# A change to a kernel

A Trainium2 kernel in raw Bass. Each change is traced through the code before it is run; then its result is given, and at the end why.

## The inputs

From the reference program:

~~~python
D_MODEL = 2048
BATCH = 1
SEQ = 256
DEPTH = 1
CHUNK = 64
Q_BLOCK = 128
N_MIXERS = 3
RMS_EPS = 1e-6
SB_HEADS = 16
SB_HEAD_DIM = D_MODEL // SB_HEADS
HG_HEADS = 16
HG_KEY_DIM = D_MODEL // HG_HEADS
HG_VAL_DIM = D_MODEL // HG_HEADS
HG_WIDTH = HG_HEADS * HG_KEY_DIM
MLA_HEADS = 16
MLA_NOPE = 128
MLA_ROPE = 64
MLA_V = 128
MLA_Q_RANK = 768
MLA_KV_RANK = 512
ROPE_THETA = 10000.0
D_FF = 4 * D_MODEL
LEFT_CHUNKS = 8
BAND = LEFT_CHUNKS + 1
MIX_WIDTH = D_MODEL
ATTN_WIDTH = MIX_WIDTH // 2
POOL_WIDTH = MIX_WIDTH - ATTN_WIDTH
HEAD_DIM = 128
N_HEADS = ATTN_WIDTH // HEAD_DIM
REL_CLIP = 128
POOL_WINDOWS = (2, 4, 8, 16)
N_POOL_GROUPS = len(POOL_WINDOWS)
POOL_GROUP = POOL_WIDTH // N_POOL_GROUPS
IN_WIDTH = 3 * ATTN_WIDTH + POOL_WIDTH
D_FF_2 = 5632
CONV_WIDTH = 3
NORM_EPS = 1e-6
_drawn_inputs = setup_inputs
def setup_inputs(seed=0):
    out = dict(first_inputs(seed))
    for name, value in second_inputs(seed + 1).items():
        if name != "x":
            out[name + "_2"] = value
    return out
def setup_inputs(seed=0):
    import zlib
    import numpy as np
    out = dict(_drawn_inputs(seed))
    spreads = {}
    factors = {'norm_mix': 3.372,
     'norm_mlp': 2.848,
     'pre_mix_g_2': 3.315,
     'rel_bias_2': 4.647,
     'pool_scale_2': 3.78,
     'post_mix_g_2': 3.456,
     'pre_ffn_g_2': 3.311,
     'conv_b_2': 6.974,
     'post_ffn_g_2': 4.804}
    for name, (base, spread) in spreads.items():
        noise = np.random.default_rng([zlib.crc32(name.encode()), seed]).standard_normal(out[name].shape)
        drawn = base * np.exp(spread * noise) if base else spread * noise
        out[name] = __import__('jax').numpy.asarray(drawn.astype(out[name].dtype))
    for name, factor in factors.items():
        out[name] = (out[name] * factor).astype(out[name].dtype)
    return out
~~~

## The kernel

This version passes the check below. Parts that the changes do not touch are left out, as marked.

~~~python
import concourse.bass as bass
from concourse import mybir
from contextlib import ExitStack
F32 = mybir.dt.float32
F32R = mybir.dt.float32r
ALU = mybir.AluOpType
ACT = mybir.ActivationFunctionType
KT = 16
TOK = 256
STRIP = 512
NRAW = 6
NW = 5
LEAD = NW - 1
EPS = 1e-6
QSCALE = 128.0 ** -0.5
WINDOWS = (2, 4, 8, 16)
class Queue:
    def __init__(self, name, sem):
        self.name, self.sem, self.count, self.items, self.met = name, sem, 0, [], {}
    def waits(self, tokens):
        for sem, value in tokens:
            if self.met.get(sem.name, 0) < value:
                self.met[sem.name] = value
                self.items.append(lambda eng, s=sem, v=value: eng.wait_ge(s, v))
    def op(self, fn, *tokens):
        self.waits(tokens)
        self.count += 1
        self.items.append(lambda eng: fn(eng).then_inc(self.sem, 1))
        return (self.sem, self.count)
    def dma(self, out, in_, sem, total, *tokens):
        self.waits(tokens)
        self.items.append(lambda eng: eng.dma_start(out, in_).then_inc(sem, 16))
        return (sem, total)
# ... lines 34 to 36 left out
def build(nc, A, out):
    with ExitStack() as ctx:
        def sb(name, shape, dt=F32):
            return ctx.enter_context(nc.sbuf_tensor(name, shape, dt))
        def sem(name):
            return ctx.enter_context(nc.semaphore(name))
        xT = sb("xT", [128, KT, TOK])
        QK = sb("QK", [128, 4096])
        raw = sb("raw", [128, NRAW * 1024])
        Wh = sb("Wh", [128, NW, 1024], F32R)
        Wl = sb("Wl", [128, NW, 1024], F32R)
        T0 = sb("T0", [128, 4, TOK])
        T1 = sb("T1", [128, 4, TOK])
        zs = sb("zs", [128, 1536])
        E = sb("E", [128, 1536])
# ... lines 52 to 62 stand in the diff
        def area(*specs):
            with ExitStack() as phase:
                return [phase.enter_context(nc.sbuf_tensor(n, sh, dt)) for n, sh, dt in specs]
        def attention_area(n):
# ... lines 67 to 73 stand in the diff
        A2, vb2, oHL2 = attention_area(2)
        hid2, = area(("hid2", [128, 24, 2 * TOK], F32R))
        xn = QK[:, :].rearrange("p (t n) -> p t n", t=2)
        qk = QK[:, :].rearrange("p (g w h q) -> p g w h q", g=2, w=2, h=4)
        mT = QK[:, :].rearrange("p (t q) -> p t q", t=KT)
        Bt = vb2[:, :].rearrange("p (h k) -> p h k", h=8)
        vbv = {n: v[:, :].rearrange("p (j t n) -> p j t n", j=2, t=2) for n, v in ((1, vb1), (2, vb2))}
        rawv = raw[:, :].rearrange("p (s n) -> p s n", s=NRAW)
        stage = raw[:, 0:4096].rearrange("p (t n) -> p t n", t=2)
        Z3 = zs[:, :].rearrange("p (h q) -> p h q", h=4)
        E3 = E[:, :].rearrange("p (h q) -> p h q", h=4)
        Z4 = zs[:, 0:1024].rearrange("p (t q) -> p t q", t=4)
        E4 = E[:, 0:1024].rearrange("p (t q) -> p t q", t=4)
        PE = Queue("pe", sem("s_pe"))
        AC = Queue("act", sem("s_act"))
        DV = Queue("dve", sem("s_dve"))
        PO = Queue("pool", sem("s_pool"))
# ... lines 91 to 97 stand in the diff
            return q.op(lambda e: e.tensor_tensor(o, a, b, op), *w)
        def stt(o, a, s, b, op0, op1, w=()):
            return DV.op(lambda e: e.scalar_tensor_tensor(out=o, in0=a, scalar=s, in1=b, op0=op0, op1=op1), *w)
        def ts(o, a, s1, s2, op0, op1=None, w=()):
            if op1 is None:
                return DV.op(lambda e: e.tensor_scalar(o, a, s1, None, op0), *w)
            return DV.op(lambda e: e.tensor_scalar(o, a, s1, s2, op0, op1), *w)
        def mm(e, o, l, r, start, stop):
            return e.matmul(o, l, r, start=start, stop=stop, skip_group_check=True)
        def rows4(r):
            return r[:, :].unsqueeze(1).broadcast_to([128, 4, TOK])
        free = {n: [] for n in ("T0", "T1", "E", "zs", "set0", "set1", "mT", "qk0", "qk1")}
# ... lines 110 to 113 left out
        def side_set():
            return 1 - now[0], free[f"set{1 - now[0]}"]
        c_id0 = PO.op(lambda e: e.memset(ident[:, :], 0.0))
        c_tr0 = PO.op(lambda e: e.memset(tri[:, :], 1.0))
        c_one = PO.op(lambda e: e.memset(ones[:, :], 1.0))
        c_ident = PO.op(lambda e: e.affine_select(out=ident[:, :], in_=ident[:, :], compare_op=ALU.not_equal, fill=1.0,
                                                  base=0, pattern=[[-1, 128]], channel_multiplier=1), c_id0)
        c_tri = PO.op(lambda e: e.affine_select(out=tri[:, :], in_=tri[:, :], compare_op=ALU.is_ge, fill=0.0,
                                                base=0, pattern=[[-1, 128]], channel_multiplier=1), c_tr0)
        V = T1[:, :, :].rearrange("p t q -> p (t q)")
        vec = V[:, 0:640].rearrange("p (j n) -> p j n", j=5)
        x_in = A["x"]
        tx = [[SP.dma(xn[:, t, c * 1024:(c + 1) * 1024], x_in[0, t * 128:(t + 1) * 128, c * 1024:(c + 1) * 1024],
                      s_x[2 * c + t], 16) for t in range(2)] for c in range(2)]
# ... lines 128 to 134 stand in the diff
            SP.dma(vec[row:row + src.shape[0], 0, :], src, s_vec, 0)
            row += src.shape[0]
        SP.dma(vec[0:88, 1:4, :], A["conv_w_2"][0].rearrange("j (t p) -> t j p", p=128), s_vec, 0)
        SP.dma(vec[0:88, 4, :], A["conv_b_2"].rearrange("o (t p) -> (o t) p", p=128), s_vec, 0)
# ... lines 139 to 146 stand in the diff
            def f(e):
                for j in range(8):
                    for t in range(2):
                        r = tp(e, ps[s][:, j // 2, (j % 2) * 256 + t * 128:(j % 2) * 256 + t * 128 + 128],
                               xn[:, t, (half * 8 + j) * 128:(half * 8 + j + 1) * 128])
                return r
            k = PE.op(f, *w, *tx[half], c_ident)
            for c in range(2):
                a = half * 8 + 4 * c
                t = DV.op(lambda e, a=a, c=c: e.tensor_copy(xT[:, a:a + 4, :].rearrange("p t q -> p (t q)"),
                                                  ps[s][:, 2 * c:2 * c + 2, :].rearrange("p b n -> p (b n)")), k)
                t_xT[a:a + 4] = [t] * 4
            free[f"set{s}"] = [t]
# ... lines 160 to 219 stand in the diff
                t_aHL[j] = split_tile(aHL[:, j, :], xT[:, j, :], G["mix"][:, j:j + 1], [t_xT[j], t_g])
        pieces = []
        def strip(w, col, ks, mov, tok, evac, kind="T", koff=0):
            for n, kp in enumerate(ks):
                src = w[kp * 256:(kp + 1) * 256, col:col + STRIP].rearrange("(t p) n -> p t n", p=128)
                pieces.append(dict(src=src, shape=2, mov=mov, kt=2 * (kp - koff), tok=tok, kind=kind, first=n == 0,
                                   last=n == len(ks) - 1, evac=evac))
# ... lines 227 to 234 stand in the diff
            dst = T1[:, :, :] if dst is None else dst
            a = act(T0[:, :, :], ps[s][:, :, TOK:2 * TOK], w=[k, *free["T0"]])
            b = tt(DV, dst, ps[s][:, :, 0:TOK], T0[:, :, :], ALU.add, w=[a, k, *w])
            free["T0"], free[f"set{s}"] = [b], [b]
            return b
        def add_to(dst, s, k, w=()):
            a = tt(DV, dst, dst, ps[s][:, :, TOK:2 * TOK], ALU.add, w=[k, *w])
            b = tt(DV, dst, dst, ps[s][:, :, 0:TOK], ALU.add, w=[a])
            free[f"set{s}"] = [b]
            return b
        def split_block(dst, src, w, wd=()):
# ... lines 246 to 248 left out
        t_oHL = [None] * KT
        q_t, k_t, v_t, s_t, a_t = {}, {}, {}, {}, {}
        vfree, afree = {0: [], 1: []}, {0: [], 1: []}
        def evac_qk(which, g, scale, r, rtok):
            def f(s, k):
                b = common(s, k, w=free["T1"])
                c = stt(qk[:, g % 2, which, :, :], T1[:, :, :], scale, rows4(r), ALU.mult, ALU.mult,
                        w=[b, state[rtok], *free[f"qk{g % 2}"]])
                free["T1"] = [c]
                (k_t if which else q_t)[g] = c
            return f
        def evac_v(g, blk):
# ... lines 261 to 267 stand in the diff
        def keep_past(buf, w):
            for b in (0, 2):
                v = buf[:, :, b * 128:(b + 1) * 128]
                x = PO.op(lambda e, v=v: e.affine_select(out=v, in_=v, compare_op=ALU.is_gt, fill=0.0, base=0,
                                                         pattern=[[0, 4], [1, 128]], channel_multiplier=-1), *w)
# ... lines 273 to 277 left out
                def m(e):
                    for h in range(4):
                        mm(e, ps[s][:, h, 0:256], kk[:, h, 0:128], q[:, h, :], True, True)
                        r = mm(e, ps[s][:, h, 256:384], kk[:, h, 128:256], q[:, h, 128:256], True, True)
                    return r
# ... lines 283 to 292 left out
        def sb_weights(g):
            def f():
                s, w = side_set()
                dst = A1[:, g % 2, :, :]
                def m(e):
                    for h in range(4):
                        mm(e, ps[s][:, h, 0:256], tri[:, :], E3[:, h, 0:256], True, False)
                        mm(e, ps[s][:, h, 128:256], ones[:, :], E3[:, h, 256:384], False, True)
                        r = mm(e, ps[s][:, h, 256:384], tri[:, :], E3[:, h, 256:384], True, True)
                    return r
                k = PE.op(m, s_t[g], c_tri, c_one, *w)
                free["E"] = [k]
                d = tt(DV, dst, Z3, ps[s][:, :, 0:384], ALU.subtract, w=[k, *afree[g % 2]])
                free[f"set{s}"], free["zs"] = [d], [d]
                d = act(dst, dst, ACT.Exp, w=[d])
                a_t[g] = keep_past(dst, [d])
            return f
        def values(g, blk):
            def f():
                s, w = side_set()
                A_, v, oHL = (A1, vbv[1], oHL1) if blk == 1 else (A2, vbv[2], oHL2)
                def m(e):
                    for h in range(4):
                        c = slice(h * 128, (h + 1) * 128)
                        mm(e, ps[s][:, h, 0:256], v[:, g % 2, 0, c], A_[:, g % 2, h, 0:256], True, False)
                        r = mm(e, ps[s][:, h, 128:256], v[:, g % 2, 1, c], A_[:, g % 2, h, 256:384], False, True)
                    return r
                k = PE.op(m, v_t[g], a_t[g], *w)
                vfree[g % 2], afree[g % 2] = [k], [k]
                hi = act(oHL[:, 4 * g:4 * g + 4, 0:TOK], ps[s][:, :, 0:TOK], w=[k])
                lo = tt(DV, oHL[:, 4 * g:4 * g + 4, TOK:2 * TOK], ps[s][:, :, 0:TOK],
                        oHL[:, 4 * g:4 * g + 4, 0:TOK].bitcast(F32), ALU.subtract, w=[hi, k])
                free[f"set{s}"] = [hi, lo]
                t_oHL[4 * g:4 * g + 4] = [[hi, lo]] * 4
            return f
        ALL8 = list(range(8))
        w_qkv = A["sb_w_qkv"][0]
        first = {}
        for g in range(4):
            for which, name in enumerate("qk"):
                first[name, g] = strip(w_qkv, which * 2048 + g * STRIP, ALL8, aHL, t_aHL,
                                       evac_qk(which, g, 1.0 if which else QSCALE, r_a, "r1"))
            first["v", g] = strip(w_qkv, 4096 + g * STRIP, ALL8, aHL, t_aHL, evac_v(g, 1), kind="N")
# ... lines 336 to 346 stand in the diff
            after(first["v", g] + 1, sb_scores(g))
            after(first["v", g] + 6, sb_weights(g))
            after((first["q", g + 1] if g < 3 else first["o"]) + 2, values(g, 1))
        def evac_residual(s4, gain=None):
            def f(s, k):
                x4 = xT[:, 4 * s4:4 * s4 + 4, :]
                b = add_to(x4, s, k)
                if gain is None:
                    return
                def tiles(a):
# ... lines 357 to 363 stand in the diff
            return f
        for s4 in range(4):
            strip(A["sb_w_o"][0], s4 * STRIP, ALL8, oHL1, t_oHL, evac_residual(s4, "mlp"))
        t_hid = [None] * 24
        def evac_relu(t0):
            def f(s, k):
                b = common(s, k, w=free["T1"])
                c = stt(T1[:, :, :], T1[:, :, :], 0.0, rows4(r_b), ALU.max, ALU.mult, w=[b, state["r2"]])
                d = act(T0[:, :, :], T1[:, :, :], ACT.Square, w=[c, *free["T0"]])
                t = split_block(hid1[:, t0:t0 + 4, :], T0[:, :, :], [d, k])
                free["T0"], free["T1"] = t, [d]
                t_hid[t0:t0 + 4] = [t] * 4
            return f
        def load_bias(s, k):
            src = bass.AP(tensor=A["rel_rows"].tensor, offset=1, ap=[[1, 128], [385, 8], [1, 256]])
# ... lines 379 to 384 left out
            def m(e):
                for j in range(4):
                    r = mm(e, ps[s][:, j, :], tri[:, :], vb2[:, j * 512:(j + 1) * 512], True, True)
                return r
# ... lines 389 to 393 left out
        at = 0
        for c, n in enumerate((6, 5, 5)):
# ... lines 396 to 399 left out
            for s4 in range(4):
                ev = evac_residual(s4, "in2" if c == 2 else None)
                if c == 2 and s4 == 3:
                    ev = (lambda ev: lambda s, k: (ev(s, k), load_bias(s, k)))(ev)
                strip(w2, s4 * STRIP, list(range(2 * at, 2 * (at + n))), hid1, t_hid, ev, koff=2 * at)
            at += n
        def norm_x(q):
            def f():
                for j in range(4 * q, 4 * q + 4):
# ... lines 409 to 415 stand in the diff
        def evac_pool(u):
            def f(s, k):
                b = common(s, k, w=free["T1"])
                un, bufs = E4, [T1, T0]
                def windows():
                    c = tt(PO, un, T1[:, :, :], rows4(r_b), ALU.mult, w=[b, state["r4"], *free["E"]])
                    w0, src = [c, *free["T0"]], un
                    for i in range(2 * u + 2):
                        sh = 1 << i
                        a = 2 if i == 2 * u + 1 else 0
                        dst = bufs[i % 2]
                        x = tt(PO, dst[:, a:4, sh:TOK], src[:, a:4, sh:TOK], src[:, a:4, 0:TOK - sh], ALU.add, w=w0)
                        y = PO.op(lambda e, dst=dst, src=src, a=a, sh=sh: e.tensor_copy(dst[:, a:4, 0:sh], src[:, a:4, 0:sh]), *w0)
                        w0, src = [x, y], dst
                    free["T0"], free["T1"], free["E"] = w0, w0, w0
                    later(2 if u == 0 else 5, lambda: means(w0))
                def means(w0):
                    t = []
                    for j in range(2):
                        g = 2 * u + j
                        tiles = slice(2 * j, 2 * j + 2)
                        B = bufs[g % 2]
# ... lines 438 to 442 left out
                    last = []
# ... lines 444 to 452 left out
            def f(s, k):
                b = common(s, k, w=free["T1"])
                free["T1"] = []
                for m in range(4):
                    n = 4 * j + m
                    t_oHL[8 + n] = split_tile(oHL2[:, 8 + n, :], T1[:, m, :], G["pool"][:, n:n + 1], [b])
                    free["T1"] = free["T1"] + t_oHL[8 + n]
            return f
        w_in = A["w_in_2"][0]
        first2 = {}
        u0 = strip(w_in, 3072, ALL8, aHL, t_aHL, evac_pool(0))
        strip(w_in, 3072 + STRIP, ALL8, aHL, t_aHL, evac_pool(1))
        for g in range(2):
            first2["q", g] = strip(w_in, g * STRIP, ALL8, aHL, t_aHL, evac_qk(0, g, QSCALE, r_b, "r4"))
            if g == 0:
                for j in range(2):
                    src = A["pool_w_2"][0][2 * j:2 * j + 2].rearrange("g (t p) n -> p (g t) n", p=128)
                    pieces.append(dict(src=src, shape=4, mov=oHL2, kt=4 * j, tok=t_pool, kind="P", first=True, last=True,
                                       evac=evac_mix(j)))
# ... lines 472 to 479 left out
        def sm_scores(g):
            def f():
# ... lines 482 to 484 left out
                def m(e):
                    for h in range(4):
                        mm(e, ps[s][:, h, 0:128], q[:, h, 0:128], kk[:, h, 0:128], True, True)
                        r = mm(e, ps[s][:, h, 128:384], q[:, h, 128:256], kk[:, h, :], True, True)
                    return r
                k = PE.op(m, q_t[g], k_t[g], *w)
                free[f"qk{g % 2}"] = [k]
                b0 = tt(DV, Z3[:, :, 0:128], ps[s][:, :, 0:128], B4[:, :, 128:256], ALU.add, w=[k, state["bias"], *free["zs"]])
# ... lines 493 to 518 left out
        def sm_turn(g):
            def f():
                s, w = side_set()
                def m(e):
                    for h in range(4):
                        for b in range(3):
                            r = tp(e, ps[s][:, h, b * 128:(b + 1) * 128], Z3[:, h, b * 128:(b + 1) * 128])
                    return r
                k = PE.op(m, *s_t[g], c_ident, *w)
                free["zs"] = [k]
                a_t[g] = act(A2[:, g % 2, :, :], ps[s][:, :, 0:384], w=[k])
                free[f"set{s}"] = [a_t[g]]
            return f
        for g in range(2):
# ... lines 533 to 579 stand in the diff
                C, name = (E4, "E") if which else (Z4, "zs")
                n0 = which * 44 + 4 * j
                def scaled():
                    u = tt(PO, T1[:, :, :], T1[:, :, :], rows4(r_b), ALU.mult, w=[b, state["r6"]])
                    free["T1"] = [u]
                    later(1, lambda: newest(u))
# ... lines 586 to 593 left out
                last = []
# ... lines 595 to 601 left out
                def gated(c):
                    if not which:
                        state["gelu"] = act(Z4, Z4, ACT.Gelu_apprx_tanh, w=[c])
                        return
                    g = tt(PO, E4, E4, Z4, ALU.mult, w=[c, state["gelu"]])
                    free["zs"] = [g]
                    def halves():
                        t = split_block(hid2[:, t0:t0 + 4, :], E4, [g, k])
# ... lines 610 to 653 stand in the diff
                s, w = side_set()
                def m(e):
                    for t in range(2):
                        for j in range(8):
                            r = tp(e, ps[s][:, 2 * t + j // 4, (j % 4) * 128:(j % 4 + 1) * 128],
                                   xT[:, 8 * c + j, t * 128:(t + 1) * 128])
                    return r
                k = PE.op(m, *w)
                for t in range(2):
                    x = act(x3n[:, t, c * 1024:(c + 1) * 1024], ps[s][:, 2 * t:2 * t + 2, :].rearrange("p b n -> p (b n)"), w=[k])
# ... lines 664 to 669 stand in the diff
            for j in range(n):
                for which in range(2):
                    i = strip(wu, which * 5632 + (at + j) * STRIP, ALL8, aHL, t_aHL, evac_conv(at + j, which, 4 * j))
# ... lines 673 to 682 stand in the diff
        def load(i):
            if i < N:
                p = pieces[i]
                dst = rawv[:, i % NRAW, :].rearrange("p (t n) -> p t n", t=p["shape"])
                w = [t_lo[i - NRAW]] if i >= NRAW else []
                t_load[i] = SP.dma(dst, p["src"], s_raw[i % NRAW], 16 * (i // NRAW + 1), *w)
        def split(i):
            if i < N:
                w = [t_load[i]] + ([t_pe[i - NW]] if i >= NW else [])
                t_hi[i] = act(Wh[:, i % NW, :], rawv[:, i % NRAW, :], w=w)
                t_lo[i] = tt(DV, Wl[:, i % NW, :], rawv[:, i % NRAW, :], Wh[:, i % NW, :].bitcast(F32), ALU.subtract,
                             w=[t_hi[i], *w])
                load(i + NRAW)
# ... lines 696 to 701 stand in the diff
                        x = mov[:, kt + t, :]
                        for m in range(4):
                            c = slice(t * 512 + m * 128, t * 512 + (m + 1) * 128)
# ... lines 705 to 719 stand in the diff
                            for t in range(2):
                                c = slice((2 * g + t) * 256 + m * 128, (2 * g + t) * 256 + (m + 1) * 128)
                                x = mov[:, kt + 2 * g + t, :]
                                mm(e, P[:, 2 * g + m, :], wh[:, c], x, t == 0, False)
                                r = mm(e, P[:, 2 * g + m, 0:TOK], wl[:, c], x[:, 0:TOK], False, t == 1)
# ... lines 725 to 731 stand in the diff
        split(0)
        turn_x(1)
        first_tiles(4, 8)
        split(1)
        first_tiles(8, 12)
        split(2)
        first_tiles(12, KT)
        split(3)
        for g, win in enumerate(WINDOWS):
            DV.op(lambda e, g=g, win=win: e.memset(ic16[:, g, :], 1.0 / win))
            t_ms = (DV.sem, DV.count)
            for t in range(win - 1):
                t_ic = DV.op(lambda e, g=g, t=t: e.memset(ic16[:, g, t:t + 1], 1.0 / (t + 1)), t_ms)
        cur = None
        for i in range(N):
            p = pieces[i]
            place[0] = i
            split(i + LEAD)
# ... lines 750 to 772 stand in the diff
        @block.sync
        def _(eng):
            SP.replay(eng)
        @block.scalar
        def _(eng):
            AC.replay(eng)
        @block.vector
        def _(eng):
            DV.replay(eng)
        @block.gpsimd
        def _(eng):
            PO.replay(eng)
        @block.tensor
        def _(eng):
# ... lines 787 to 790 left out
def kernel(**inputs):
# ... lines 792 to 797 left out
    rows = _np.asarray(inputs["rel_bias_2"])[0, :, ::-1]
# ... lines 799 to 807 left out
~~~

## The check

Each version is built for the chip and then run in the instruction-level simulator with its race detector on. The run must end, and the outputs must be finite and agree with the reference within bounds. A version can fail by a data race, a semaphore race, a deadlock, NaN or inf, wrong values, a read of memory that it has not written, or a refusal by the build. The simulator fills memory that was never written with NaN and refuses most reads of bytes that still belong to an earlier tile.

## Change 1, to the kernel above

~~~diff
--- before.py
+++ after.py
@@ -52,11 +52,11 @@
         ident = sb("ident", [128, 128])
         tri = sb("tri", [128, 128])
         ones = sb("ones", [128, 128])
-        gains = sb("gains", [128, 136])
+        gains = sb("gains", [128, 120])
         conv = sb("conv", [128, 4, 88])
         r_a = sb("r_a", [128, TOK])
         r_b = sb("r_b", [128, TOK])
-        rs = sb("rs", [128, 12])
+        rs = sb("rs", [128, 24])
         small = sb("small", [128, 16])
         ic16 = sb("ic16", [128, 4, 16])
         ps = [ctx.enter_context(nc.psum_tensor(f"ps{i}", [128, 4, 512], F32)) for i in range(2)]
@@ -67,7 +67,7 @@
             return area((f"A{n}", [128, 2, 4, 384], F32), (f"vb{n}", [128, 4096 // 2], F32),
                         (f"oHL{n}", [128, KT, 2 * TOK], F32R))
         aHL, = area(("aHL", [128, KT, 2 * TOK], F32R))
-        x3n, yn = area(("x3n", [128, 2, 2048], F32), ("yn", [128, 2, 2048], F32))
+        x3n, g_row = area(("x3n", [128, 2, 2048], F32), ("g_row", [128, 2048], F32))
         sb("front", [128, 8192])
         A1, vb1, oHL1 = attention_area(1)
         hid1, = area(("hid1", [128, 24, 2 * TOK], F32R))
@@ -91,7 +91,7 @@
         SP = Queue("sp", None)
         s_raw = [sem(f"s_raw{i}") for i in range(NRAW)]
         s_x = [sem(f"s_x{i}") for i in range(4)]
-        s_vec, s_bt, s_out = sem("s_vec"), sem("s_bt"), sem("s_out")
+        s_vec, s_bt, s_gr, s_out = sem("s_vec"), sem("s_bt"), sem("s_gr"), sem("s_out")
         def act(o, i, f=ACT.Copy, w=(), **kw):
             return AC.op(lambda e: e.activation(o, i, f, **kw), *w)
         def tt(q, o, a, b, op, w=()):
@@ -128,7 +128,7 @@
         row = 0
         vec_loads = 0
         for name in ("norm_mix", "norm_mlp", "final_norm", "pre_mix_g_2", "post_mix_g_2", "pre_ffn_g_2",
-                     "post_ffn_g_2", "pool_scale_2"):
+                     "pool_scale_2"):
             a = A[name]
             src = a.rearrange("(t p) -> t p", p=128) if len(a.shape) == 1 else a.rearrange("o (t p) -> (o t) p", p=128)
             vec_loads += 1
@@ -139,8 +139,8 @@
         t_vec = (s_vec, 16 * (vec_loads + 2))
         def tp(e, o, i, n=128):
             return e.transpose(o, i, ident[0:n, 0:n])
-        G = {n: gains[:, 16 * j:16 * j + 16] for j, n in enumerate(("mix", "mlp", "final", "pre2", "post2", "ffn", "pffn"))}
-        G["pool"], G["in2"] = gains[:, 112:120], gains[:, 120:136]
+        G = {n: gains[:, 16 * j:16 * j + 16] for j, n in enumerate(("mix", "mlp", "final", "pre2", "post2", "ffn"))}
+        G["pool"], G["in2"] = gains[:, 96:104], gains[:, 104:120]
         t_xT = [None] * KT
         def turn_x(half):
             s, w = next_set()
@@ -160,60 +160,74 @@
         turn_x(0)
         s, w = next_set()
         def f(e, s=s):
-            tp(e, ps[s][:, 0, 0:120], vec[0:120, 0, :], 120)
+            tp(e, ps[s][:, 0, 0:104], vec[0:104, 0, :], 104)
             for j in range(4):
                 r = tp(e, ps[s][:, 1, j * 88:(j + 1) * 88], vec[0:88, 1 + j, :], 88)
             return r
         k = PE.op(f, t_vec, c_ident)
-        t_g = DV.op(lambda e, s=s: e.tensor_copy(gains[:, 0:120], ps[s][:, 0, 0:120]), k)
+        t_g = DV.op(lambda e, s=s: e.tensor_copy(gains[:, 0:104], ps[s][:, 0, 0:104]), k)
         t_cv = DV.op(lambda e, s=s: e.tensor_copy(conv[:, :, :].rearrange("p j n -> p (j n)"), ps[s][:, 1, 0:352]), k)
-        t_gG = DV.op(lambda e: e.tensor_tensor(gains[:, 120:136], gains[:, 32:48], gains[:, 48:64], ALU.mult), t_g)
+        t_gG = DV.op(lambda e: e.tensor_tensor(gains[:, 104:120], gains[:, 32:48], gains[:, 48:64], ALU.mult), t_g)
         free[f"set{s}"], free["T1"] = [t_cv], [k]
         t_aHL = [None] * KT
         def split_tile(dst, src, gain, w, wd=()):
             h = act(dst[:, 0:TOK], src, w=w, scale=gain)
             l = stt(dst[:, TOK:2 * TOK], src, gain, dst[:, 0:TOK].bitcast(F32), ALU.mult, ALU.subtract, w=[h, *w, *wd])
             return [h, l]
-        def squares(strip, src, w, q=None, odd=None):
-            q = q or PO
+        def squares(strip, src, w, odd=None):
             name, B = (odd or ("T1", T1)) if strip % 2 else ("E", E4)
             a = act(B[:, :, :], src, ACT.Square, w=[*w, *free[name]])
-            b = tt(q, B[:, 0:2, :], B[:, 0:2, :], B[:, 2:4, :], ALU.add, w=[a])
-            c = tt(q, Z4[:, strip, :], B[:, 0, :], B[:, 1, :], ALU.add, w=[b, *free["zs"]])
+            b = tt(PO, B[:, 0:2, :], B[:, 0:2, :], B[:, 2:4, :], ALU.add, w=[a])
+            if strip == 0:
+                c = tt(PO, Z4[:, 0, :], B[:, 0, :], B[:, 1, :], ALU.add, w=[b, *free["zs"]])
+            else:
+                b = tt(PO, B[:, 0, :], B[:, 0, :], B[:, 1, :], ALU.add, w=[b])
+                c = tt(PO, Z4[:, 0, :], Z4[:, 0, :], B[:, 0, :], ALU.add, w=[b, state["sum"]])
             free[name] = [c]
-            state["squared"] = a
-            return c
+            state["sum"] = c
         rc_a, rc_b = rs[:, 8:10], rs[:, 10:12]
-        def rms(parts, col, row=None, times=None):
-            s, fr = side_set()
-            def f(e):
-                for t in range(2):
-                    for j in range(4):
-                        r = mm(e, ps[s][:, 0, t:t + 1], Z4[:, j, t * 128:(t + 1) * 128], ones[:, 0:1], j == 0, j == 3)
-                return r
-            k = PE.op(f, *parts, *fr, c_one)
-            free["zs"] = [k]
-            mean, root, y, h = (rs[:, 2 * j:2 * j + 2] for j in range(4))
-            v = ts(mean, ps[s][:, 0, 0:2], 1.0 / 2048, EPS, ALU.mult, ALU.add, w=[k])
-            p = act(root, mean, ACT.Sqrt, w=[v])
-            a = DV.op(lambda e: e.reciprocal(y, root), p)
+        row_sums = rs[:, 12:20].rearrange("p (t j) -> p t j", t=2)
+        def root(col, total, w, times=None, meanwhile=None):
+            mean, r, y, h = (rs[:, 2 * j:2 * j + 2] for j in range(4))
+            v = ts(mean, total, 1.0 / 2048, EPS, ALU.mult, ALU.add, w=w)
+            p = act(r, mean, ACT.Sqrt, w=[v])
+            if meanwhile:
+                meanwhile()
+            a = DV.op(lambda e: e.reciprocal(y, r), p)
             a = tt(DV, h, y, y, ALU.mult, w=[a])
             a = tt(DV, h, h, mean, ALU.mult, w=[a])
             a = ts(h, h, -0.5, 1.5, ALU.mult, ALU.add, w=[a])
             a = tt(DV, col, y, h, ALU.mult, w=[a])
-            free[f"set{s}"] = [v]
             if times is not None:
                 a = tt(DV, col, col, times, ALU.mult, w=[a])
-            if row is None:
-                return a, None
-            D = E[:, 0:TOK]
+            return v, a
+        def rms(col, times=None):
+            s, fr = side_set()
+            def f(e):
+                for t in range(2):
+                    r = mm(e, ps[s][:, 0, t:t + 1], Z4[:, 0, t * 128:(t + 1) * 128], ones[:, 0:1], True, True)
+                return r
+            k = PE.op(f, state["sum"], *fr, c_one)
+            free["zs"] = [k]
+            v, a = root(col, ps[s][:, 0, 0:2], [k], times)
+            free[f"set{s}"] = [v]
+            return a
+        def diagonal(col, a):
+            D = zs[:, 512:512 + TOK]
             for t in range(2):
-                d = ts(D[:, t * 128:(t + 1) * 128], ident[:, :], col[:, t:t + 1], None, ALU.mult, w=[a, c_ident, *free["E"]])
-            k = PE.op(lambda e: mm(e, ps[s][:, 1, 0:TOK], ones[:, :], D, True, True), d, v)
-            x = act(row[:, :], ps[s][:, 1, 0:TOK], w=[k])
-            free[f"set{s}"], free["E"] = [x], [k]
-            return a, x
-        parts = [None] * 4
+                d = ts(D[:, t * 128:(t + 1) * 128], ident[:, :], col[:, t:t + 1], None, ALU.mult, w=[a, c_ident, *free["zs"]])
+            return D, d
+        def spread(col, a, row):
+            D, d = diagonal(col, a)
+            def turned():
+                s, fr = side_set()
+                k = PE.op(lambda e: mm(e, ps[s][:, 1, 0:TOK], ones[:, :], D, True, True), d, *fr)
+                x = act(row[:, :], ps[s][:, 1, 0:TOK], w=[k])
+                free[f"set{s}"], free["zs"] = [x], [k]
+                return x
+            return turned
+        def ready_sqrt():
+            act(rs[:, 20:21], ones[:, 0:1], ACT.Sqrt, w=[c_one])
         state = {}
         def first_tiles(a, b):
             for j in range(a, b):
@@ -227,8 +241,9 @@
             return len(pieces) - len(ks)
         jobs = {}
         place = [0]
-        def after(i, job):
-            jobs.setdefault(i, []).append(job)
+        def after(i, job, ahead=False):
+            at = jobs.setdefault(i, [])
+            at.insert(0 if ahead else len(at), job)
         def later(n, job):
             after(place[0] + n, job)
         def common(s, k, dst=None, w=()):
@@ -261,7 +276,7 @@
             def f(s, k):
                 col, tok = (rc_a, state["r1c"]) if blk == 1 else (rc_b, state["r4c"])
                 for t in range(2):
-                    a = act(vbv[blk][:, g % 2, t, :], ps[s][:, t, :], w=[k, tok, *vfree[g % 2]], scale=col[:, t:t + 1])
+                    a = act(vbv[blk][:, g % 2, t, :], ps[s][:, t, :], w=[k[t], tok, *vfree[g % 2]], scale=col[:, t:t + 1])
                 free[f"set{s}"] = [a]
                 v_t[g] = a
             return f
@@ -336,11 +351,15 @@
         first["o"] = len(pieces)
         def r_job(name, col, row, times=None):
             def f():
-                state[name + "c"], state[name] = rms(parts, col, row, times)
+                state[name + "c"] = rms(col, times)
+                turned = spread(col, state[name + "c"], row)
+                def g():
+                    state[name] = turned()
+                after(place[0] + 1, g, ahead=True)
             return f
         for j in range(4):
             def first_squares(j=j):
-                parts[j] = squares(j, xT[:, 4 * j:4 * j + 4, :], [t_xT[4 * j]])
+                squares(j, xT[:, 4 * j:4 * j + 4, :], [t_xT[4 * j]])
             after(j, first_squares)
         after(5, r_job("r1", rc_a, r_a))
         for g in range(4):
@@ -357,7 +376,7 @@
                     for j in (a, a + 1):
                         t_aHL[j] = split_tile(aHL[:, j, :], xT[:, j, :], G[gain][:, j:j + 1], [b, k])
                 def sums():
-                    parts[s4] = squares(s4, x4, [b])
+                    squares(s4, x4, [b])
                 later(0 if s4 == 3 else 1, sums)
                 later(1, lambda: tiles(4 * s4))
                 later(2, lambda: tiles(4 * s4 + 2))
@@ -409,7 +428,7 @@
                     t = stt(xT[:, j, :], xT[:, j, :], G["final"][:, j:j + 1], r_a[:, :], ALU.mult, ALU.mult,
                             w=[state["r3"], *t_aHL[j]])
                 def sums():
-                    parts[q] = squares(q, xT[:, 4 * q:4 * q + 4, :], [t], odd=("mT", mT[:, 0:4, :]))
+                    squares(q, xT[:, 4 * q:4 * q + 4, :], [t], odd=("mT", mT[:, 0:4, :]))
                 later(1, sums)
             return f
         t_pool = [None] * 8
@@ -533,47 +552,60 @@
             after(first2["v", g] + 1, sm_scores(g))
             after(first2["v", g] + 6, sm_turn(g))
             after((first2["q", 1] if g == 0 else first2["o"]) + 2, values(g, 2))
+        JUNK = T0[:, :, :].rearrange("p t q -> p (t q)")
+        def square_rows(t, j, src, w):
+            o = JUNK[:, t * 512:(t + 1) * 512]
+            x = act(o, src, ACT.Square, w=[*w, *free["T0"]], accum_out=row_sums[:, t, j:j + 1])
+            free["T0"] = [x]
+            return x
+        def row_total(w):
+            total = rs[:, 22:24]
+            return total, DV.op(lambda e: e.tensor_reduce(total, row_sums, mybir.AxisListType.X, ALU.add), *w)
         def evac_mixed(s4):
             def f(s, k):
-                dst = mT[:, 4 * s4:4 * s4 + 4, :]
-                b = common(s, k, dst=dst, w=[k])
+                cs = slice(s4 * STRIP, (s4 + 1) * STRIP)
+                q, c = [], []
+                for t in range(2):
+                    q.append(square_rows(t, s4, ps[s][:, t, :], [k[t]]))
+                    c.append(DV.op(lambda e, t=t: e.tensor_copy(xn[:, t, cs], ps[s][:, t, :]), k[t]))
+                free[f"set{s}"] = [*q, *c]
                 if s4 < 3:
-                    def sums():
-                        parts[s4] = squares(s4, dst, [b])
-                    later(1, sums)
                     return
-                parts[s4] = squares(s4, dst, [b], DV)
-                _, state["r5"] = rms(parts, rc_a, r_a)
-                def begin(a, n):
-                    t = [stt(mT[:, j, :], mT[:, j, :], G["post2"][:, j:j + 1], r_a[:, :], ALU.mult, ALU.mult, w=[state["r5"]])
-                         for j in range(a, a + n)]
-                    t = [tt(PO, xT[:, j, :], xT[:, j, :], mT[:, j, :], ALU.add, w=[t[j - a]]) for j in range(a, a + n)]
-                    return [(j, t[j - a], act(aHL[:, j, 0:TOK], xT[:, j, :], w=[t[j - a], k], scale=G["ffn"][:, j:j + 1]))
-                            for j in range(a, a + n)]
-                def end(begun):
-                    for j, t, h in begun:
+                total, a = row_total(q)
+                v, a = root(rc_a, total, [a])
+                D, d = diagonal(rc_a, a)
+                def turn(j, b):
+                    def m(e):
+                        for i in range(2):
+                            for t in range(2):
+                                r = mm(e, ps[s][:, b, i * 256 + t * 128:i * 256 + (t + 1) * 128],
+                                       xn[:, t, (j + i) * 128:(j + i + 1) * 128], D[:, t * 128:(t + 1) * 128], True, True)
+                        return r
+                    return PE.op(m, d, *bank_free[b // 2])
+                def tiles(j0):
+                    b0 = j0 // 2 % 4
+                    ks = [turn(j0 + i, b0 + i // 2) for i in (0, 2)]
+                    ht = []
+                    for i in range(4):
+                        j, b = j0 + i, b0 + i // 2
+                        t = stt(xT[:, j, :], ps[s][:, b, i % 2 * 256:i % 2 * 256 + 256], G["post2"][:, j:j + 1], xT[:, j, :],
+                                ALU.mult, ALU.add, w=[ks[i // 2]])
+                        ht.append((j, t, act(aHL[:, j, 0:TOK], xT[:, j, :], w=[t], scale=G["ffn"][:, j:j + 1])))
+                    bank_free[b0 // 2] = [t]
+                    free[f"set{s}"], free["zs"] = [t], [ks[1]]
+                    for j, t, h in ht:
                         lo = stt(aHL[:, j, TOK:2 * TOK], xT[:, j, :], G["ffn"][:, j:j + 1], aHL[:, j, 0:TOK].bitcast(F32),
                                  ALU.mult, ALU.subtract, w=[t, h])
                         t_aHL[j] = [h, lo]
-                        if j % 4 == 3:
-                            def sums(j=j, t=t):
-                                parts[j // 4] = squares(j // 4, xT[:, j - 3:j + 1, :], [t])
-                            later(2, sums)
-                def step(a, begun):
-                    def g():
-                        end(begun)
-                        if a < KT:
-                            later(1, step(a + 2, begin(a, 2)))
-                    return g
-                done = begin(0, 4)
-                end(done[0:2])
-                for n in (4, 6, 8):
-                    done = done[2:] + begin(n, 2)
-                    end(done[0:2])
-                later(0, step(10, done[2:]))
+                    later(2, lambda: squares(j0 // 4, xT[:, j0:j0 + 4, :], [t]))
+                bank_free = [[*q, *c], [*q, *c]]
+                tiles(0)
+                for n in (1, 2, 3):
+                    later(n, lambda n=n: tiles(4 * n))
             return f
         for s4 in range(4):
-            strip(A["w_o_2"][0], s4 * STRIP, [4, 5, 6, 7, 0, 1, 2, 3], oHL2, t_oHL, evac_mixed(s4))
+            strip(A["w_o_2"][0], s4 * STRIP, [4, 5, 6, 7, 0, 1, 2, 3], oHL2, t_oHL, evac_mixed(s4), kind="N")
+        after(first2["o"] + 16, ready_sqrt)
         def evac_conv(j, which, t0):
             def f(s, k):
                 b = common(s, k, w=free["T1"])
@@ -610,44 +642,28 @@
                         free["E"] = t
                         t_hid[t0:t0 + 4] = [t] * 4
                     later(1, halves)
-                later(0 if "r6" in state else 1, scaled)
-            return f
-        def turn_y(s4, s, w):
-            def m(e):
-                for t in range(2):
-                    for j in range(4):
-                        r = tp(e, ps[s][:, t, j * 128:(j + 1) * 128], mT[:, 4 * s4 + j, t * 128:(t + 1) * 128])
-                return r
-            return PE.op(m, *w)
+                later(0 if "r6" in state else 2, scaled)
+            return f
         def evac_y(c, s4):
             def f(s, k):
-                dst = mT[:, 4 * s4:4 * s4 + 4, :]
+                cs = slice(s4 * STRIP, (s4 + 1) * STRIP)
                 if c == 0:
-                    common(s, k, dst=dst, w=[k])
+                    for t in range(2):
+                        y = DV.op(lambda e, t=t: e.tensor_copy(xn[:, t, cs], ps[s][:, t, :]), k[t])
+                    free[f"set{s}"] = [y]
                     return
-                b = add_to(dst, s, k)
-                def sums():
-                    parts[s4] = squares(s4, dst, [b], DV if s4 == 3 else PO)
-                def gain():
-                    for j in range(4 * s4, 4 * s4 + 4):
-                        x = act(mT[:, j, :], mT[:, j, :], w=[b, state["squared"]], scale=G["pffn"][:, j:j + 1])
-                    return x
-                def turned(x):
-                    s, w = side_set()
-                    k = turn_y(s4, s, [x, *w])
-                    for t in range(2):
-                        x = act(yn[:, t, s4 * 512:(s4 + 1) * 512], ps[s][:, t, :], w=[k])
-                    free[f"set{s}"] = [x]
-                    state["yn"] = x
+                y = [tt(DV, xn[:, t, cs], xn[:, t, cs], ps[s][:, t, :], ALU.add, w=[k[t]]) for t in range(2)]
+                free[f"set{s}"] = [y[1]]
+                q = [square_rows(t, s4, xn[:, t, cs], [y[t]]) for t in range(2)]
+                def gained(t, engine, o):
+                    return tt(engine, o, xn[:, t, cs], g_row[:, cs], ALU.mult, w=[y[t], q[t], state["g_row"]])
                 if s4 < 3:
-                    later(1, sums)
-                    later(2, lambda: later(1, lambda x=gain(): turned(x)))
+                    state["yg"] = [gained(t, PO, xn[:, t, cs]) for t in range(2)]
                     return
-                sums()
-                x = gain()
-                state["r7c"], _ = rms(parts, rc_a)
-                state["y3"] = turn_y(3, s, [x, *free[f"set{s}"]])
-                state["y3set"] = s
+                g = [gained(0, DV, xn[:, 0, cs])]
+                total, a = row_total(q)
+                _, state["r7c"] = root(rc_a, total, [a], meanwhile=lambda: g.append(gained(1, DV, xn[:, 1, cs])))
+                state["yg"] += g
             return f
         def turn_x3(c):
             def f():
@@ -664,6 +680,9 @@
                 free[f"set{s}"] = [x]
                 state["x3n"] = x
             return f
+        def gain_rows():
+            src = bass.AP(tensor=A["post_ffn_g_2"].tensor, offset=0, ap=[[0, 128], [1, 2048]])
+            state["g_row"] = AC.dma(g_row[:, :], src, s_gr, 16, t_pe[place[0]])
         wu, wd = A["w_up_2"][0], A["w_down_2"][0]
         at = 0
         for c, n in enumerate((6, 5)):
@@ -673,10 +692,12 @@
                     if at + j + which == 0:
                         after(i + 8, r_job("r6", rc_b, r_b))
             for s4 in range(4):
-                i = strip(wd, s4 * STRIP, list(range(2 * at, 2 * (at + n))), hid2, t_hid, evac_y(c, s4), koff=2 * at)
+                i = strip(wd, s4 * STRIP, list(range(2 * at, 2 * (at + n))), hid2, t_hid, evac_y(c, s4), kind="N", koff=2 * at)
                 if c == 1 and s4 == 0:
+                    after(i + 1, gain_rows)
                     after(i + 6, turn_x3(0))
                     after(i + 8, turn_x3(1))
+                    after(i + 12, ready_sqrt)
             at += n
         N = len(pieces)
         t_load, t_hi, t_lo, t_pe = {}, {}, {}, {}
@@ -696,6 +717,17 @@
         def products(i, s, p):
             wh, wl, mov = Wh[:, i % NW, :], Wl[:, i % NW, :], p["mov"]
             P, kt = ps[s], p["kt"]
+            def rows(q):
+                def f(e):
+                    for t in range(2):
+                        c = slice(t * 512, (t + 1) * 512)
+                        hi = mov[:, kt + t, q * 128:(q + 1) * 128]
+                        lo = mov[:, kt + t, TOK + q * 128:TOK + (q + 1) * 128]
+                        mm(e, P[:, q, :], hi, wh[:, c], p["first"] and t == 0, False)
+                        mm(e, P[:, q, :], hi, wl[:, c], False, False)
+                        r = mm(e, P[:, q, :], lo, wh[:, c], False, p["last"] and t == 1)
+                    return r
+                return f
             def f(e):
                 if p["kind"] == "T":
                     for t in range(2):
@@ -705,15 +737,6 @@
                             end = p["last"] and t == 1
                             mm(e, P[:, m, :], wh[:, c], x, p["first"] and t == 0, False)
                             r = mm(e, P[:, m, 0:TOK], wl[:, c], x[:, 0:TOK], False, end)
-                elif p["kind"] == "N":
-                    for t in range(2):
-                        c = slice(t * 512, (t + 1) * 512)
-                        for q in range(2):
-                            hi = mov[:, kt + t, q * 128:(q + 1) * 128]
-                            lo = mov[:, kt + t, TOK + q * 128:TOK + (q + 1) * 128]
-                            mm(e, P[:, q, :], hi, wh[:, c], p["first"] and t == 0, False)
-                            mm(e, P[:, q, :], hi, wl[:, c], False, False)
-                            r = mm(e, P[:, q, :], lo, wh[:, c], False, p["last"] and t == 1)
                 else:
                     for g in range(2):
                         for m in range(2):
@@ -725,7 +748,7 @@
                 return r
             n = p["shape"]
             w = [t_hi[i], t_lo[i]] + [t for j in range(kt, kt + n) for t in p["tok"][j]]
-            return f, w
+            return [rows(0), rows(1)] if p["kind"] == "N" else [f], w
         for i in range(NRAW):
             load(i)
         first_tiles(0, 4)
@@ -750,23 +773,27 @@
             w = []
             if p["first"]:
                 cur, w = next_set()
-            f, wp = products(i, cur, p)
-            t_pe[i] = PE.op(f, *w, *wp)
+            fs, wp = products(i, cur, p)
+            k = [PE.op(f, *w, *wp) for f in fs]
+            t_pe[i] = k[-1]
             if p["last"]:
-                p["evac"](cur, t_pe[i])
+                p["evac"](cur, k if p["kind"] == "N" else t_pe[i])
             for job in jobs.pop(i, ()):
                 job()
         for i in sorted(jobs):
             for job in jobs[i]:
                 job()
         n_out = 0
-        s = state["y3set"]
-        for t in range(2):
-            for c, y, w in ((slice(0, 1536), yn[:, t, 0:1536], state["yn"]), (slice(1536, 2048), ps[s][:, t, :], state["y3"])):
-                d = stt(stage[:, t, c], y, rc_a[:, t:t + 1], x3n[:, t, c], ALU.mult, ALU.add,
-                        w=[state["r7c"], w, state["x3n"], t_lo[N - 1]])
-                q = AC if n_out % 2 else SP
-                q.dma(out[0, t * 128:(t + 1) * 128, c], stage[:, t, c], s_out, 0, d)
+        wait = [state["r7c"], *state["yg"], state["x3n"], t_lo[N - 1]]
+        for c in range(4):
+            for t in range(2):
+                cs, r = slice(c * 512, (c + 1) * 512), rc_a[:, t:t + 1]
+                if c == 1:
+                    d = act(stage[:, t, cs], xn[:, t, cs], w=wait, scale=r)
+                    d = tt(PO, stage[:, t, cs], stage[:, t, cs], x3n[:, t, cs], ALU.add, w=[d])
+                else:
+                    d = stt(stage[:, t, cs], xn[:, t, cs], r, x3n[:, t, cs], ALU.mult, ALU.add, w=wait)
+                SP.dma(out[0, t * 128:(t + 1) * 128, cs], stage[:, t, cs], s_out, 0, d)
                 n_out += 1
         SP.waits([(s_out, 16 * n_out)])
         block = ctx.enter_context(nc.Block())
~~~

### Trace

1. The diff, in order.
 - `gains` 136→120 columns, `rs` 12→24.
 - `yn` is replaced by `g_row` [128,2048] beside `x3n`, over `aHL`. Semaphore `s_gr` is new.
 - `post_ffn_g_2` leaves the vector loads, so the gains transpose takes 104 rows and G is re-indexed.
 - `squares` keeps a running sum in `Z4[:,0,:]`. `rms` is split into `root`, `rms`, `diagonal` (in `zs[512:768]`) and `spread` (turned one piece later).
 - `evac_v` takes `k[t]`. `r_job` queues its second half ahead.
 - `evac_mixed` and `evac_y` work on token rows in `xn`, with `row_sums` and T0 as junk.
 - `gain_rows` is a DMA on the ACT queue. Kind "N" becomes two PE ops, one per bank. The tail output is rewritten.

2. Vector rows. Six names of 16 rows plus 8 for the pool make 104; the waited total is 16*(7+2). `G["pool"]` is 96:104 and `in2` is 104:120, inside 120 columns. The product of 32:48 and 48:64 is final times pre2, as named. `post2` is index 4 (64:80) and `ffn` index 5. This closes.

3. `rs` layout: 0:8 scratch, 8:12 rc_a and rc_b, 12:20 row_sums, 20 the Sqrt warm-up, 22:24 total. Nothing overlaps. `ready_sqrt` writes column 20 twice on ACT, but between the two calls ACT waits on DV and PE tokens that follow later ACT work, so the writes are ordered. The space change is -64 and +48 bytes per partition, and the `aHL` overlay holds 24 KiB in place of 32.

4. Does the running sum lose an ordering? Strip 0 writes `Z4[:,0,:]` after `free["zs"]`; strips 1 to 3 wait on `state["sum"]`. `rms` waits on `state["sum"]` and sets `free["zs"]=[k]`. The in-place second `b` on Pool waits on the first. The sum over partitions is one matmul per t with start and stop both true, so clearing bits hurts no open group.

5. Does D survive until it is turned? For r1, the job at piece 5 writes D and the job at 6 turns it; evac at 7 reads `state["r1"]`. `sb_scores(0)` writes zs at `first["v",0]+1` = 17. For r6 the job is at i+8 and `g` is inserted at the head of i+9. The first `scaled` is placed at i+7+2 = i+9, behind `g`, so the key exists. The main loop calls evac before `jobs.pop`, and `g` goes to the next piece, so it is not lost. The r2 to r4 job places are left out.

6. Kind "N". `rows(0)` fills bank 0 and `rows(1)` bank 1, each started at `p["first"] and t == 0` and carried over all pieces. `t_pe[i] = k[-1]` covers both ops. A reader released by `k[0]` reads bank 0 while PE writes bank 1: different banks. Layout: stationary is 128 tokens of `mov`, moving is 512 weight columns; the result is token rows, as `xn` expects.

7. `evac_mixed`, s4 = 0. `xn` lies on QK. PE reads of qk precede `k[t]`, and the Trainium skill says matmuls complete in program order. ACT squares `ps[s][:, t, :]` into T0 after `free["T0"]`; DV copies the same bank into `xn`. Both wait only on `k[t]`: may ACT and DVE read one bank at once? Nothing orders them. The Trainium skill's PSUM page says that two engines on one bank × quadrant collide on silicon, reads included. Whether the simulator's detector counts two reads is not shown; no bytes are written by either, so as a memory race it has no conflicting write. This stays open as a risk. The printed passing evacuations order such ACT/DVE pairs through data, so they give no evidence either way.

8. `evac_mixed`, s4 = 3. `tensor_reduce` waits for the last two squares; ACT is strict FIFO, so earlier columns of `row_sums` are in. All eight columns have been written by then. D waits for `a` and `free["zs"]`. `turn(0,0)` and `turn(2,1)` write banks 0 and 1 after q and c; `tiles(4)` uses banks 2 and 3; `tiles(8)` returns to 0 and 1 after the last stt of `tiles(0)`; `tiles(12)` returns to 2 and 3 likewise. DV reads bank 0 after `ks[0]` while PE writes bank 1. Output is xn^T times a diagonal, giving feature rows by token, and stt applies post2 and adds xT: shapes [128,256].

9. Do the conv pieces find their tokens? With p the last o piece, `tiles(0)` runs at p, `tiles(4)` at p+1, `tiles(8)` at p+2, `tiles(12)` at p+3. Piece p+1+m needs tiles 2m and 2m+1: p+3 needs 4 and 5, p+5 needs 8 and 9, p+7 needs 12 and 13. All are set before. The conv strip holds the other PSUM set until p+9, by when `free[set s]` is the last stt. Squares at p+2 to p+5 write `zs[0:256]`, clear of D at 512:768, and odd strips use T1 before the conv evac at p+8. No cycle appears: each token was issued earlier.

10. Dropped `k` in the aHL activation: the stt it waits on has waited on a later PE token, so the old `aHL` readers are done.

11. `evac_y`. Chunk 0 copies to `xn` on DV after `k[t]`, after all PE reads of `xn` by `turn`. Chunk 1 adds in place, ACT squares `xn` into T0, then the gain multiplication waits on `y[t]`, `q[t]` and `g_row`. `row_sums` is rewritten after DV's earlier reduce, through `y[t]`. The reduce waits on q. For s4 = 3 both multiplications are on DV, and `yg` collects them with Pool's s4 = 2 tokens; Pool's own earlier columns stand behind the same counter.

12. `gain_rows` waits on `t_pe[i+1]` of a down strip, after the last matmul that reads `aHL`. The source is a stride-0 broadcast of 2048 contiguous values, legal as a DMA source; `s_gr` reaches 16 once. `x3n` and `g_row` are allocated together, so they do not overlap.

13. Tail. `stage` lies on raw slots 0 to 3; `t_lo[N-1]` follows `t_hi[N-1]`, so raw is free. For c = 1, ACT writes, Pool adds after `d`, and the DMA waits on Pool. Eight DMAs make the wait 16*8.

14. The semaphores, aliases, bank turns and job order close. The riskiest new access is the ACT and DVE reading of `ps[s][:, t, :]` together in `evac_mixed`; as memory accesses both are reads, both after `k[t]`, and the next writers wait on `[*q, *c]`. The forecast is a pass, with a bank conflict as the main alternative.

Verdict before the run: it passes the check (chance of passing: 68 in 100).

### Result

The version failed with a data race.

~~~text
PsumBankConflict: PSUM bank conflict (core 0): Activation READ(ps0) and the earlier DVE READ(ps0) both use PSUM bank 0, partitions 0-31, and nothing orders them: the earlier instruction is DVE instruction #766 and engine Activation is only synchronized with DVE instructions through #761.
Prior Instruction I-6837 : DVE TensorCopy wait:S[s_pe]>=543 out=[dt.float32@QK_set:[[4096, 128], [1, 512]]] in=[dt.float32@ps0_set:[[2048, 128], [1, 512]]]  update:S[s_dve]++1
Current Instruction I-3284 : ACT Activation wait:S[s_pe]>=543 out=[dt.float32@T0_set:[[1024, 128], [1, 512]], dt.float32@rs_set+12:[[24, 128], [1, 1]]] in=[dt.float32@ps0_set:[[2048, 128], [1, 512]], 0, 1, 0] func=ActivationFunctionType.Square  update:S[s_act]++1
~~~

## Trying a fix

Step 7 found it: at `rs_set+12` (s4 = 0, t = 0) Activation's Square and DVE's TensorCopy both wait only for `s_pe` 543 and read `ps0` bank 0; the detector counts two reads. A repair must order the pair; waiting on `q[t]` covers every strip and both banks.

~~~diff
--- before.py
+++ after.py
@@ -568,5 +568,5 @@
                 for t in range(2):
                     q.append(square_rows(t, s4, ps[s][:, t, :], [k[t]]))
-                    c.append(DV.op(lambda e, t=t: e.tensor_copy(xn[:, t, cs], ps[s][:, t, :]), k[t]))
+                    c.append(DV.op(lambda e, t=t: e.tensor_copy(xn[:, t, cs], ps[s][:, t, :]), k[t], q[t]))
                 free[f"set{s}"] = [*q, *c]
                 if s4 < 3:
~~~

Each copy now starts after the square of the same bank has completed, so no two engines hold that bank together. `q[t]` is issued just before its copy and depends only on earlier tokens, so no cycle arises, and no count or space changes. `evac_y` squares from `xn` and needs no such wait. What remains is a later fault that the stop hid, in the diagonal turns, the down strips or the tail; recounting those showed none. Chance of passing: 85 in 100.

The patched version passed the check.

The run confirms that ordering each copy after the square of its bank ends the reported conflict, and that no fault the check can find lay behind it; the patched version was not run on a chip. The wait cures the fault. It gives up the overlap of ACT and DVE on one bank: ACT may still square bank 1 while DVE copies bank 0. The printed lines show no other place to mend.

## Why change 1 failed

The rule is on the Trainium skill's PSUM page: two engines may not use one bank × quadrant at the same time, reads against reads included. Before the change, `common` ordered its DVE add after the ACT read, and the squares read `mT` in SBUF. On a chip, ScalarE and VectorE reading together raised `PSUM_COLLISION` on 20 of 20 executes, with status 1004 and mostly wrong data for colliding readers.

The trace in hindsight. Step 7 reached the exact pair and asked the right question, then left it open: "as a memory race it has no conflicting write". It leaned toward a detector that looks only for writes. The check's failure list names a data race and does not mention PSUM bank conflicts; the result shows that such a conflict is reported as a data race. The rule that the step itself cites already made the code unsafe on a chip.

Step 14 named the pair as the riskiest access, yet closed it with `[*q, *c]`. That list protects the next writers of the set and orders nothing between the two readers. The patched version leaves the list as it was and adds the missing order on the copy itself.

To carry over. When two of TensorE, ScalarE and VectorE access the same PSUM bank × quadrant, reading or writing, check that one is ordered after the other, by its token or through a chain of waits. A PE token that two readers share does not order them against each other, and two reads already collide.
